# A change to a kernel

A Trainium2 kernel in raw Bass. Each change is traced through the code before it is run; then its result is given, and at the end why.

## The inputs

From the reference program:

~~~python
D_MODEL = 1024
BATCH = 1
SEQ = 256
DEPTH = 1
HEAD_DIM = 64
N_HEADS_DIL = 8
N_HEADS_MOBA = 8
N_HEADS_SELF = N_HEADS_DIL + N_HEADS_MOBA
DIL_WIDTH = N_HEADS_DIL * HEAD_DIM
MOBA_WIDTH = N_HEADS_MOBA * HEAD_DIM
MIX_WIDTH = DIL_WIDTH + MOBA_WIDTH
DILATION_PAIRS = ((128, 1), (512, 4), (2048, 16))
MOBA_BLOCK = 256
MOBA_TOPK = 3
MOBA_QCHUNK = 16
N_BUCKETS = 32
MAX_DISTANCE = 2048
N_MEM = 256
N_HEADS_MEM = 4
HEAD_DIM_MEM = D_MODEL // N_HEADS_MEM
D_FF = 2816
CONV_WIDTH = 3
EPS = 1e-6
NEG_INF = -1e30
DEPTH_2 = 2
CTX_LEN = 256
GRID_W = 64
NA_WIDTH = D_MODEL // 2
NA_HEADS = NA_WIDTH // HEAD_DIM
NA_WIN_ROWS = 8
NA_WIN_COLS = 16
NA_QCB = 16
NA_KCB = 32
RW_WIDTH = D_MODEL // 4
RW_HEADS = RW_WIDTH // HEAD_DIM
RW_DECAY_RANK = 64
RW_A_RANK = 64
RW_GATE_RANK = 128
RW_LORA = RW_DECAY_RANK + RW_A_RANK + RW_GATE_RANK
RW_IN = 3 * RW_WIDTH + 2 * RW_LORA
RW_GN_EPS = 64e-5
CV_WIDTH = D_MODEL // 4
CV_CONV_LEN = 31
MIX_WIDTH_2 = NA_WIDTH + RW_WIDTH + CV_WIDTH
def setup_inputs(seed=0):
    out = dict(first_inputs(seed))
    for name, value in second_inputs(seed + 1).items():
        if name != "x":
            out[name + "_2"] = value
    return out
def setup_inputs(seed=0):
    import zlib
    import numpy as np
    out = dict(_drawn_inputs(seed))
    spreads = {}
    factors = {'g_out_dil': 3.897,
     'g_out_moba': 4.06,
     'g_cross': 8.0,
     'g_mem': 8.0,
     'g_ffn': 3.938,
     'conv_b': 4.537,
     'norm1_g_2': 5.891,
     'norm2_g_2': 11.057,
     'na_rpb_2': 31.826,
     'rw_w2_2': 4.67,
     'rw_k_k_2': 43.776,
     'rw_k_a_2': 3.961,
     'rw_gn_g_2': 64.0,
     'rw_gn_b_2': 64.0,
     'cv_dw_b_2': 59.266,
     'cv_ln_g_2': 51.504,
     'cv_ln_b_2': 64.0,
     'final_g_2': 8.4}
    for name, (base, spread) in spreads.items():
        noise = np.random.default_rng([zlib.crc32(name.encode()), seed]).standard_normal(out[name].shape)
        drawn = base * np.exp(spread * noise) if base else spread * noise
        out[name] = jnp.asarray(drawn.astype(out[name].dtype))
    for name, factor in factors.items():
        out[name] = (out[name] * factor).astype(out[name].dtype)
    return out
~~~

## The kernel

This version passes the check below. Parts that the changes do not touch are left out, as marked.

~~~python
import math
from contextlib import ExitStack
import numpy as np
import concourse.bass as bass
from concourse import mybir
F32 = mybir.dt.float32
U32 = mybir.dt.uint32
ALU = mybir.AluOpType
ACT = mybir.ActivationFunctionType
AX_X = mybir.AxisListType.X
P = 128
SEQ = 256
T2 = 2 * SEQ
D = 1024
DT = D // P
# ... lines 16 to 18 left out
D_FF = 2816
D_FFE = 3584
# ... lines 21 to 26 left out
RW_WIDTH = 256
# ... lines 28 to 39 left out
CTX = slice(0, SEQ)
LAT = slice(SEQ, T2)
BOTH = slice(0, T2)
# ... lines 43 to 51 left out
def shape_tables():
    p = np.arange(P)
    tab = {}
# ... lines 55 to 64 left out
        tab[name] = m
# ... lines 66 to 71 left out
        before = (row < col) if d == 0 else (row > col)
# ... lines 73 to 99 left out
        self.sem, self.base = sem, 0
    def at(self, n):
        return self.base + n
# ... lines 103 to 111 left out
        at = 0
# ... lines 113 to 137 left out
        self.pr, self.first, self.n, self.layer = pr, first, n, layer
# ... lines 139 to 144 left out
        self.step = pr.counted("mod_sum_step")
        self.picked, self.added = pr.counted("mod_picks_set"), pr.counted("mod_rows_added")
        self.moved, self.turned = pr.counted("mod_rows_moved"), pr.counted("rows_turned")
        self.bank = None
# ... lines 149 to 195 left out
        nc, pr, half = self.pr.nc, self.pr, self.n // 2
# ... lines 197 to 220 left out
class Recurrence:
    def __init__(self, pr, zr, bm, km, pc, vtok, causal, levels, eye, ytok, first_out):
        self.pr, self.nc = pr, pr.nc
# ... lines 224 to 236 left out
        self.made, self.masked, self.picked, self.seeded = c("pairs_made"), c("pairs_masked"), c("level_picked"), c("xt_seeded")
# ... lines 238 to 430 left out
        S = self.pr.bank[6:8]
# ... lines 432 to 486 left out
    def scan_dve(self, dve, s):
        nc, W = self.nc, self.W[s % 2]
        DU = self.pr.bank[4]
        S = self.pr.bank[6:8]
        for c in range(2):
# ... lines 492 to 503 left out
            for d in range(2):
                both = self.state[:, 2 * d:2 * d + 2]
                nc.vector.tensor_tensor(both, S[d][:, 0:2 * P].rearrange("p (f n) -> p f n", f=2), both, ALU.add).then_inc(self.carried.sem, 1)
            dve.wait_ge(self.dready.sem, self.dready.at(n + 1))
            for d in range(2):
                both = self.state[:, 2 * d:2 * d + 2]
# ... lines 510 to 545 left out
class Projection:
    def __init__(self, pr, banks, groups, before):
        self.pr, self.nc, self.banks, self.before = pr, pr.nc, banks, before
        self.made = pr.counted("out_tile_made")
# ... lines 550 to 553 left out
        for g in groups:
# ... lines 555 to 558 left out
            for _ in range(n):
                pr.release.append((self.made.sem, self.made.at(len(self.tiles))))
        pr.taken = w
# ... lines 562 to 565 left out
    def tensor(self, pe):
        for t, (g, w, j, _, _) in enumerate(self.tiles):
# ... lines 568 to 585 left out
            last.then_inc(self.made.sem, 1)
            yield
    def vector(self, dve):
        yield
        for t, (_, _, _, engine, evac) in enumerate(self.tiles):
            if engine == "vector":
                dve.wait_ge(self.made.sem, self.made.at(t + 1))
                evac(dve, self.bank(t)).then_inc(self.emptied["vector"].sem, 1)
            yield
    def scalar(self, act):
        yield
        for t, (_, _, _, engine, evac) in enumerate(self.tiles):
            if engine == "scalar":
                act.wait_ge(self.made.sem, self.made.at(t + 1))
# ... lines 600 to 605 left out
class Preparation:
# ... lines 607 to 610 left out
        self.pr, self.nc, self.layer, self.n = pr, pr.nc, layer, n_phases
# ... lines 612 to 623 left out
        self.step = c("shift_step")
        self.lora, self.ranked, self.opened = c("lora_ready"), c("lora_summed"), c("lora_opened")
        self.granked, self.gated = c("gates_summed"), c("gates_moved")
        self.turned, self.vmoved = c("v_turned"), c("v_moved")
        self.chain, self.exps, self.ex = c("factor_step"), c("exponents_ready"), c("factor_exp")
        self.ksq, self.ksum, self.kinv, self.rooted = c("kk_squared"), c("kk_summed"), c("kk_inverted"), c("rows_rooted")
# ... lines 630 to 632 left out
    def take_products(self):
        ar, both = self.pr.arena, range(2)
# ... lines 635 to 641 left out
        self.kk, self.sq = self.sh[:, 8:10], self.zr[0][:, :, 0]
# ... lines 643 to 652 left out
    def shift_in(self, n):
        j = self.ORDER[n]
        def fn(act, bank):
            act.wait_ge(self.edged.sem, self.edged.at(2))
            if n >= self.PAD:
                act.wait_ge(self.step.sem, self.step.at(2 * (n - self.PAD + 1)))
# ... lines 659 to 687 left out
    def tensor(self, pe):
        nc, pr, sh, B = self.nc, self.pr, self.sh, self.B
# ... lines 690 to 692 left out
        for p in range(self.n):
            if p in self.RANK:
# ... lines 695 to 698 left out
                else:
                    pe.wait_ge(self.gated.sem, self.gated.at(1))
                    pe.wait_ge(self.vmoved.sem, self.vmoved.at(2))
# ... lines 702 to 713 left out
            if p == self.TURN:
                pe.wait_ge(self.step.sem, self.step.at(2 * 4))
# ... lines 716 to 721 left out
            if p == self.KEYSUM:
                pe.wait_ge(self.ksq.sem, self.ksq.at(1))
                for f in range(2):
                    nc.tensor.matmul(B[2 + f], pr.tab("headones"), self.sq[:, f], start=True, stop=True).then_inc(self.ksum.sem, 1)
# ... lines 726 to 732 left out
            if p == self.NORM:
                pe.wait_ge(self.tap.sem, self.tap.at(CV_LEN))
                pe.wait_ge(self.chain.sem, self.chain.at(self.marks["bonus"]))
                for f in range(2):
                    last = nc.tensor.matmul(B[0][:, 0:self.nt], pr.tab("ones"), self.o[:, f], start=f == 0, stop=f == 1)
# ... lines 738 to 741 left out
                    last = nc.tensor.matmul(B[1][:, 0:self.nt], pr.tab("ones"), self.tmp[:, f], start=f == 0, stop=f == 1)
                last.then_inc(self.cvsum.sem, 1)
            yield
    def scalar(self, act):
        nc, pr, sh, B = self.nc, self.pr, self.sh, self.B
        for _ in range(self.lead):
            yield
        for p in range(self.n):
            if p in self.LORA:
                d = self.LORA[p]
                act.wait_ge(self.step.sem, self.step.at(4 if d else 12))
# ... lines 753 to 767 left out
            if p == self.TURN:
                for i in range(2):
                    act.wait_ge(self.turned.sem, self.turned.at(i + 1))
                    nc.scalar.activation(self.vtok[:, 2 * i:2 * i + 2].rearrange("p t n -> p (t n)"), B[2 + i], ACT.Copy).then_inc(self.vmoved.sem, 1)
# ... lines 772 to 778 left out
            if p == self.KEYROOT:
                act.wait_ge(self.kinv.sem, self.kinv.at(1))
                nc.scalar.activation(self.sq, self.sq, ACT.Sqrt).then_inc(self.rooted.sem, 1)
# ... lines 782 to 797 left out
    def vector(self, dve, lin):
        nc, pr, sh, B, layer = self.nc, self.pr, self.sh, self.B, self.layer
# ... lines 800 to 804 left out
        def after(last):
            nonlocal n
            last.then_inc(self.chain.sem, 1)
            n += 1
            dve.wait_ge(self.chain.sem, self.chain.at(n))
        for _ in range(self.lead):
            yield
        for p in range(self.n):
            i = p - self.FIRST - 2
            if 0 <= i < 10:
# ... lines 815 to 817 left out
                nc.vector.scalar_tensor_tensor(s, self.pad[i % self.PAD][:, :, 0:SEQ], pr.col(f"mu_prev{layer}", j), s, ALU.mult, ALU.add).then_inc(self.step.sem, 1)
                dve.wait_ge(self.step.sem, self.step.at(2 * i + 1))
                nc.vector.scalar_tensor_tensor(s, self.pad[i % self.PAD][:, :, 2:SEQ + 2], pr.col(f"mu_next{layer}", j), s, ALU.mult, ALU.add).then_inc(self.step.sem, 1)
# ... lines 821 to 840 left out
            if p == self.KEYS:
                dve.wait_ge(self.step.sem, self.step.at(20))
# ... lines 843 to 846 left out
                nc.vector.tensor_tensor(self.sq, self.kk, self.kk, ALU.mult).then_inc(self.ksq.sem, 1)
            if p == self.KEYROOT:
# ... lines 849 to 852 left out
                nc.vector.reciprocal(self.sq, self.sq).then_inc(self.kinv.sem, 1)
# ... lines 854 to 861 left out
            if p == self.KEYNORM:
                dve.wait_ge(self.rooted.sem, self.rooted.at(1))
# ... lines 864 to 919 left out
        self.chain.count = n
class Linear:
    def __init__(self, pr, groups, loads=(), side=None, side_at=()):
        self.pr, self.nc, self.groups, self.loads, self.side = pr, pr.nc, groups, loads, side
        self.used, self.held, self.landed = pr.tile_used, pr.counted("held_group_made"), pr.counted("next_loads_landed")
        self.evs = {n: pr.counted(f"banks_emptied_by_{n}") for n in ("vector", "scalar")}
        self.first = t = pr.taken
        self.start, self.ends = [], []
        for g in groups:
            n = -(-g["rows"] // (TILE_K * P))
            if g.get("again"):
# ... lines 931 to 934 left out
        pr.taken = self.end = t
# ... lines 936 to 941 left out
    def kept(self, gi):
        return sum(1 for g in self.groups[:gi + 1] if g.get("held"))
    def wait_made(self, eng, gi):
        if self.groups[gi].get("held"):
# ... lines 946 to 948 left out
    def wait_emptied(self, eng, gi):
        for name in self.groups[gi]["evac"]:
            eng.wait_ge(self.evs[name].sem, self.evs[name].at(self.emptied(gi, name)))
# ... lines 952 to 956 left out
    def tensor(self, pe):
        nc, pr, groups, side = self.nc, self.pr, self.groups, self.side
        for gi, g in enumerate(groups):
            beside = g.get("beside", ())
            if gi >= 2:
                self.wait_emptied(pe, gi - 2)
            if gi >= 1:
                for norm in groups[gi - 1].get("beside", ()):
                    norm.taken(pe)
            total = g["rows"] // P
            passes = g.get("passes", (None,))
            for n_pass, tok in enumerate(passes):
                k0 = 0
                for i in range(self.start[gi], self.ends[gi]):
# ... lines 971 to 991 left out
                    if g.get("held"):
# ... lines 993 to 997 left out
                    for norm in beside:
                        if n_pass == 0 and norm.place == i - self.start[gi]:
                            if gi:
                                self.wait_emptied(pe, gi - 1)
                            norm.add_up(pe, self.banks(gi + 1)[norm.bank])
# ... lines 1003 to 1010 stand in the diff
        if self.side:
            self.side.load(pool)
    def vector(self, dve):
        side, groups = self.side, self.groups
        if side:
            side.set_picks(dve)
        for gi, g in enumerate(groups):
            for norm in g.get("beside", ()):
                norm.root_and_scale(dve, self.banks(gi + 1)[norm.bank])
            for s in self.sums[gi]:
# ... lines 1021 to 1026 stand in the diff
                    dve.wait_ge(self.evs["scalar"].sem, self.evs["scalar"].at(self.emptied(gi, "scalar")))
                g["evac"]["vector"](dve, self.banks(gi)).then_inc(self.evs["vector"].sem, 1)
            if "vector_then" in g:
                g["vector_then"](dve)
        if side:
            side.finish(dve, self.banks(len(groups))[1])
    def scalar(self, act):
        for dst, src in self.loads:
            act.dma_start(dst, src).then_inc(self.landed.sem, 16)
        for gi, g in enumerate(self.groups):
            for norm in g.get("beside", ()):
                norm.square(act, self.arrived(norm))
            for norm in g.get("beside", ()):
                norm.root_and_shift(act)
            if "scalar" in g["evac"]:
                self.wait_made(act, gi)
                if g.get("scalar_after_vector"):
# ... lines 1044 to 1047 left out
    def close(self):
# ... lines 1049 to 1051 left out
        for norm in [x for g in self.groups for x in g.get("beside", ())]:
# ... lines 1053 to 1058 left out
class Entry:
    def __init__(self, pr, layer, mod, gain, down, bank, mean, final):
        self.pr, self.nc, self.layer, self.mod, self.gain, self.down, self.bank, self.final = pr, pr.nc, layer, mod, gain, down, bank, final
        self.x, self.h = (lambda k: pr.xT[:, k, LAT]), (lambda k: pr.hT[:, k, LAT])
        self.n = 2 if final else 1
        self.sq = pr.arena.take("entry_squares", DT, self.n, SEQ)
# ... lines 1065 to 1071 stand in the diff
        nc, pr, mod, gain = self.nc, self.pr, self.mod, self.gain
        for n in range(2):
            for k in range(DT):
                last = nc.vector.tensor_scalar(gain[:, n, k, :], mod[:, (3 * n + 1) * DT + k, :], 1.0, pr.col(f"norm{n + 1}_g{self.layer}", k), ALU.add, ALU.mult)
        last.then_inc(self.made.sem, 1)
        dve.wait_ge(self.made.sem, self.made.at(1))
        if self.final:
            g = pr.cols("g_final", DT)
            nc.vector.tensor_tensor(self.both[:, 0], g, gain[:, 0, :, 0], ALU.mult).then_inc(self.made.sem, 1)
            nc.vector.tensor_tensor(self.both[:, 1], g, g, ALU.mult).then_inc(self.made.sem, 1)
            dve.wait_ge(self.made.sem, self.made.at(3))
    def wait_added(self, eng, k):
        d = self.down
        if k < 4:
            d.wait_emptied(eng, 0)
        elif k < 7:
            eng.wait_ge(self.added.sem, self.added.at(k - 3))
        else:
            d.wait_emptied(eng, len(d.groups) - 1)
    def square(self, act):
# ... lines 1092 to 1109 stand in the diff
        nc, mean, rstd, n = self.nc, self.mean, self.rstd, self.n
        dve.wait_ge(self.summed.sem, self.summed.at(1))
        nc.vector.tensor_scalar(mean, self.bank[:, 0:SEQ], 1.0 / D, EPS, ALU.mult, ALU.add).then_inc(self.step.sem, 1)
        dve.wait_ge(self.step.sem, self.step.at(1))
        if self.final:
            nc.vector.scalar_tensor_tensor(rstd, mean, EPS * D, self.bank[:, SEQ:2 * SEQ], ALU.mult, ALU.add).then_inc(self.step.sem, 1)
            dve.wait_ge(self.step.sem, self.step.at(2))
        nc.vector.reciprocal(rstd, rstd if self.final else mean).then_inc(self.step.sem, 1)
        dve.wait_ge(self.rooted.sem, self.rooted.at(1))
        for k in range(DT):
            scale = self.both[:, 0, k:k + 1] if self.final else self.gain[:, 0, k, 0:1]
            nc.vector.scalar_tensor_tensor(self.h(k), self.x(k), scale, rstd, ALU.mult, ALU.mult).then_inc(self.scaled.sem, 1)
        if self.final:
            nc.vector.reciprocal(mean, mean).then_inc(self.step.sem, 1)
    def root_and_shift(self, act):
        act.wait_ge(self.step.sem, self.step.at(self.n + 1))
        self.nc.scalar.activation(self.rstd, self.rstd, ACT.Sqrt, scale=float(D) if self.final else 1.0).then_inc(self.rooted.sem, 1)
        for k in range(DT):
            act.wait_ge(self.scaled.sem, self.scaled.at(k + 1))
            self.nc.scalar.activation(self.h(k), self.h(k), ACT.Identity, bias=self.mod[:, k, 0:1]).then_inc(self.shifted.sem, 1)
        if self.final:
            act.wait_ge(self.step.sem, self.step.at(4))
            self.nc.scalar.activation(self.mean, self.mean, ACT.Sqrt).then_inc(self.rooted.sem, 1)
    def norm_rows(self, dve):
        dve.wait_ge(self.scaled.sem, self.scaled.at(DT))
        dve.wait_ge(self.rooted.sem, self.rooted.at(2))
        for k in range(DT):
            self.nc.vector.scalar_tensor_tensor(self.x(k), self.x(k), self.pr.col("g_final", k), self.mean, ALU.mult, ALU.mult)
    def wait_scaled(self, pe, k):
# ... lines 1139 to 1155 stand in the diff
    def square(self, act, arrived):
# ... lines 1157 to 1171 stand in the diff
        nc.vector.reciprocal(rstd, rstd).then_inc(self.chain.sem, 1)
        dve.wait_ge(self.rooted.sem, self.at(self.rooted, 1))
        for k in range(self.n_tiles):
            nc.vector.scalar_tensor_tensor(self.dst(k), self.src(k), self.gain(k), rstd, ALU.mult, ALU.mult).then_inc(self.scaled.sem, 1)
    def root_and_shift(self, act):
        act.wait_ge(self.chain.sem, self.at(self.chain, 2))
        self.nc.scalar.activation(self.rstd, self.rstd, ACT.Sqrt).then_inc(self.rooted.sem, 1)
        if self.shift:
            for k in range(self.n_tiles):
                act.wait_ge(self.scaled.sem, self.at(self.scaled, k + 1))
                self.nc.scalar.activation(self.dst(k), self.dst(k), ACT.Identity, bias=self.shift(k)).then_inc(self.shifted.sem, 1)
    def wait_scaled(self, pe, k):
        q = self.shifted if self.shift else self.scaled
# ... lines 1185 to 1187 left out
            q.advance(n)
        if not self.freed:
            self.free()
    def free(self):
        self.pr.arena.free(f"norm{self.slot}_squares", f"norm{self.slot}_rstd")
# ... lines 1193 to 1199 stand in the diff
    def __init__(self, norms):
        self.norms = norms
    def wait_scaled(self, pe, k):
        n = self.norms[0].n_tiles
        self.norms[k // n].wait_scaled(pe, k % n)
class Program:
    def __init__(self, nc, ins, out, ctx):
        self.nc, self.ins, self.out, self.ctx = nc, ins, out, ctx
# ... lines 1208 to 1210 left out
        self.hT = self.sb("normed", [P, DT, T2])
# ... lines 1212 to 1215 left out
        self.bank = [ctx.enter_context(nc.psum_tensor(f"bank{i}", [P, 512], F32))[:, :] for i in range(8)]
        self.slot_full = [self.counted(f"slot{i}_full") for i in range(WEIGHT_SLOTS)]
        self.tile_used = self.counted("tile_used")
        self.weights, self.release = [], []
        self.issued = 0
        self.taken = 0
        self.small_at = 0
        self.vec = {}
    def sb(self, name, shape, dt=F32):
        return self.ctx.enter_context(self.nc.sbuf_tensor(name, shape, dt))
    def counted(self, name):
        if name not in self.counts:
            self.counts[name] = Counted(self.ctx.enter_context(self.nc.semaphore(name)))
        return self.counts[name]
    def tab(self, name):
        a, n = TABLE_AT[name]
        return self.table[:, a:a + n]
    def table_src(self, first, last=None):
# ... lines 1234 to 1247 left out
    def load_weights(self, sync):
        while self.issued < min(len(self.weights), self.taken + WEIGHT_SLOTS):
# ... lines 1250 to 1279 left out
    def head_attention(self, pairs, bias_in=None):
# ... lines 1281 to 1285 left out
        pr = self.arena.take("pr", 6, keys)
        pt = self.arena.take("pt", 4, keys)
        st = self.arena.take("st", 6, 4)
        ident = self.tab("ident")
        S, PT, O = self.bank[0:4], self.bank[4:6], self.bank[6:8]
# ... lines 1291 to 1430 left out
        pr = self.arena.take("pr", 2, keys)
# ... lines 1432 to 1434 left out
        S = self.bank[0:3]
# ... lines 1436 to 1550 left out
    def opening(self, specs, memT):
# ... lines 1552 to 1560 left out
        at, places = 0, []
# ... lines 1562 to 1575 left out
        diag = ar.take("diag", 2, P)
        dump = ar.take("squares", 2, D)
        tabs, rb = ar.take("buckets", 2, T2), ar.take("rel_bias", 16)
        lines, zero = ar.take("lines", 2, T2), ar.take("zero", 254)
        ident = self.tab("ident")
# ... lines 1581 to 1590 stand in the diff
            def _(act):
                act.dma_start(self.table[:, :], ins["tables"][:, 0:RESIDENT_COLS]).then_inc(consts.sem, 16)
                act.dma_start(tok[:, 0, 1], ins["x"][0, P:2 * P, :]).then_inc(xin.sem, 16)
                act.wait_ge(cleared.sem, cleared.at(1))
                for src, a, n in places[1::2]:
                    act.dma_start(rows[a % P:a % P + n, a // P, :], src).then_inc(vin_odd.sem, 16)
                act.wait_ge(xin.sem, xin.at(32))
                for t in range(2):
                    nc.scalar.activation(dump[:, t], tok[:, 0, t], ACT.Square, accum_out=st[:, t:t + 1]).then_inc(squared.sem, 1)
                act.wait_ge(chain.sem, chain.at(2))
                nc.scalar.activation(st[:, 4:6], st[:, 4:6], ACT.Sqrt).then_inc(rooted.sem, 1)
# ... lines 1602 to 1605 left out
                act.wait_ge(vmoved.sem, vmoved.at(1))
# ... lines 1607 to 1609 left out
            def _(sync):
# ... lines 1611 to 1617 left out
                for i in range(2):
                    sync.dma_start(self.bias_dram.ap()[8 * i:8 * i + 8, :], lines[0:8, i]).then_inc(stored.sem, 16)
                sync.wait_ge(stored.sem, stored.at(32))
# ... lines 1621 to 1632 left out
            def _(pe):
# ... lines 1634 to 1639 left out
                for t in range(2):
                    for b in range(2):
                        turn(self.bank[2 * t + b], tok[:, 0, t], b).then_inc(raw.sem, 1)
                pe.wait_ge(rawm.sem, rawm.at(1))
                pe.wait_ge(gin.sem, gin.at(16))
                nc.tensor.transpose(self.bank[0][:, 0:DT], grow[0:DT, :], ident[0:DT, 0:DT]).then_inc(gturned.sem, 1)
                for t in range(2):
                    pe.wait_ge(diagm.sem, diagm.at(t + 1))
                    for b in range(2):
# ... lines 1649 to 1651 left out
                        last.then_inc(normed.sem, 1)
                pe.wait_ge(cleared.sem, cleared.at(3))
                pe.wait_ge(bin_.sem, bin_.at(32))
                for i in range(2):
                    pe.wait_ge(rawm.sem, rawm.at(i + 2))
                    nc.tensor.matmul(self.bank[1 + i][0:8, :], rb[0:N_BUCKETS + 1, 8 * i:8 * i + 8], tabs[0:N_BUCKETS + 1, i], start=True, stop=True).then_inc(made.sem, 1)
                pe.wait_ge(vin.sem, vin.at(16 * len(places[0::2])))
                pe.wait_ge(vin_odd.sem, vin_odd.at(16 * len(places[1::2])))
                pe.wait_ge(rawm.sem, rawm.at(4))
                for g in range(groups):
                    last = nc.tensor.transpose(self.bank[3][:, g * P:(g + 1) * P], rows[:, g, :], ident)
                last.then_inc(vturned.sem, 1)
                pe.wait_ge(win.sem, win.at(32))
                for i in range(2):
                    for t in range(2):
                        for b in range(2):
                            q = 2 * t + b
                            if i == 0 and q == 0:
                                pe.wait_ge(gmoved.sem, gmoved.at(1))
                                pe.wait_ge(vmoved.sem, vmoved.at(1))
# ... lines 1672 to 1677 left out
            def _(dve):
# ... lines 1679 to 1681 left out
                dve.wait_ge(squared.sem, squared.at(2))
                nc.vector.tensor_scalar(st[:, 2:4], st[:, 0:2], 1.0 / D, EPS, ALU.mult, ALU.add).then_inc(chain.sem, 1)
                dve.wait_ge(chain.sem, chain.at(1))
                nc.vector.reciprocal(st[:, 4:6], st[:, 2:4]).then_inc(chain.sem, 1)
                for i in range(2):
                    dve.wait_ge(raw.sem, raw.at(i + 1))
                    t, b = i // 2, i % 2
                    nc.vector.tensor_copy(xT[:, 4 * b:4 * b + 4, SEQ + t * P:SEQ + (t + 1) * P],
                                          self.bank[i].rearrange("p (k n) -> p k n", k=4)).then_inc(rawm.sem, 1)
                dve.wait_ge(rooted.sem, rooted.at(1))
                for t in range(2):
                    nc.vector.tensor_scalar(diag[:, t], ident, st[:, 4 + t:5 + t], None, ALU.mult).then_inc(diagm.sem, 1)
                for i in range(2, 4):
                    dve.wait_ge(raw.sem, raw.at(i + 1))
                    t, b = i // 2, i % 2
                    nc.vector.tensor_copy(xT[:, 4 * b:4 * b + 4, SEQ + t * P:SEQ + (t + 1) * P],
                                          self.bank[i].rearrange("p (k n) -> p k n", k=4)).then_inc(rawm.sem, 1)
# ... lines 1699 to 1701 left out
                for i in range(4):
                    dve.wait_ge(normed.sem, normed.at(i + 1))
# ... lines 1704 to 1706 left out
                for i in range(2):
                    dve.wait_ge(made.sem, made.at(i + 1))
                    nc.vector.tensor_copy(lines[0:8, i], self.bank[1 + i][0:8, :]).then_inc(linem.sem, 1)
                dve.wait_ge(vturned.sem, vturned.at(1))
                nc.vector.tensor_copy(self.vectors, self.bank[3][:, 0:groups * P]).then_inc(vmoved.sem, 1)
                dve.wait_ge(vmoved.sem, vmoved.at(1))
                for l in range(2):
                    last = nc.vector.tensor_tensor(self.keep[:, 10 * l:10 * l + 10], self.cols(f"mu_prev{l}", 10), self.cols(f"mu_next{l}", 10), ALU.add)
                last.then_inc(kstep.sem, 1)
                dve.wait_ge(kstep.sem, kstep.at(1))
# ... lines 1717 to 1758 left out
    def block_one(self):
# ... lines 1760 to 1780 left out
        F = lambda rows, act, evac, **kw: dict(kind="F", rows=rows, act=act, evac=evac, **kw)
        T = lambda rows, act, evac, **kw: dict(kind="T", rows=rows, act=act, evac=evac, **kw)
        at = lambda a: (lambda j: a[:, j])
# ... lines 1784 to 1802 left out
        heads_norms = [Norm(self, n, lambda k, n=n: y[:, n * half_w + k], lambda k, n=n: h(n * half_w + k), lambda k, name=name: self.col(name, k), SEQ,
                            n_tiles=half_w, place=n, bank=2 + n) for n, name in enumerate(("g_out_dil", "g_out_moba"))]
# ... lines 1805 to 1915 left out
    def rwkv_out(self, layer, y, gate, bonus):
# ... lines 1917 to 1920 left out
        sq, sums = ar.take("sq", 2, nt * RW_WIDTH), ar.take("head_sums", 2, 3, n)
# ... lines 1922 to 1925 left out
        mean, centred, squared = self.counted("head_mean"), self.counted("head_centred"), self.counted("head_squared")
        var, rooted, normed = self.counted("head_var"), self.counted("rooted"), self.counted("head_normed")
        turned, gained, summed = self.counted("y_turned"), self.counted("head_gained"), self.counted("heads_gated")
        with nc.Block() as block:
            @block.vector
            def _(dve):
# ... lines 1932 to 1938 left out
                for d in range(2):
                    dve.wait_ge(squared.sem, squared.at(d + 1))
                    nc.vector.tensor_reduce(sums[:, d, 1], heads(sq[:, d]), AX_X, ALU.add).then_inc(var.sem, 1)
# ... lines 1942 to 1945 left out
                for d in range(2):
                    dve.wait_ge(rooted.sem, rooted.at(d + 1))
                    nc.vector.tensor_tensor(heads(rows[d]), heads(rows[d]), spread(sums[:, d, 2]), ALU.mult).then_inc(normed.sem, 1)
                out = self.hT[:, 4:6, tok]
                for d in range(2):
                    dve.wait_ge(gained.sem, gained.at(2 * d + 2))
                    x = o[:, 2 * d:2 * d + 2]
                    nc.vector.tensor_tensor(x, x, gate[d][:, :, tok], ALU.mult).then_inc(summed.sem, 1)
                    dve.wait_ge(summed.sem, summed.at(2 * d + 1))
                    nc.vector.tensor_tensor(out, bonus[:, :, tok] if d == 0 else out, x, ALU.add).then_inc(summed.sem, 1)
                    dve.wait_ge(summed.sem, summed.at(2 * d + 2))
            @block.tensor
            def _(pe):
                for d in range(2):
                    pe.wait_ge(normed.sem, normed.at(d + 1))
                    for f in range(2):
                        for t in range(nt):
                            last = nc.tensor.transpose(self.bank[2 * d + f][:, t * P:(t + 1) * P], y[:, d, t0 + t, f * P:(f + 1) * P], self.tab("ident"))
                        last.then_inc(turned.sem, 1)
            @block.scalar
            def _(act):
                for d in range(2):
                    act.wait_ge(centred.sem, centred.at(d + 1))
                    nc.scalar.activation(sq[:, d], rows[d], ACT.Square).then_inc(squared.sem, 1)
                for d in range(2):
                    act.wait_ge(var.sem, var.at(3 * d + 3))
                    nc.scalar.activation(sums[:, d, 2], sums[:, d, 1], ACT.Sqrt).then_inc(rooted.sem, 1)
                for i in range(4):
                    act.wait_ge(turned.sem, turned.at(i + 1))
                    nc.scalar.activation(o[:, i], self.bank[i][:, 0:nt * P], ACT.Identity, bias=self.col(f"gn_b{layer}", i % 2),
                                         scale=self.col(f"gn_g{layer}", i % 2)).then_inc(gained.sem, 1)
        for q, k in ((mean, 4), (centred, 2), (squared, 2), (var, 6), (rooted, 2), (normed, 2), (turned, 4), (gained, 4), (summed, 4)):
            q.advance(k)
        ar.free("sq", "head_sums", "o")
    def block_two(self, down):
        nc, ins, ar = self.nc, self.ins, self.arena
        xT, hT = self.xT, self.hT
        at = lambda a: (lambda j: a[:, j])
        mean = self.smallcols(SEQ)
        for layer in range(2):
            ctx = layer == 0
            seqs = [CTX, LAT] if ctx else [LAT]
            own = BOTH if ctx else LAT
            mod = self.mod[layer]
            gain = self.smallcols(32).rearrange("p (n k c) -> p n k c", n=2, c=2)
            ctx_norm = Norm(self, 0, lambda k: xT[:, k, CTX], lambda k: hT[:, k, CTX], lambda k: gain[:, 0, k, 1:2], SEQ,
                            shift=lambda k: mod[:, k, 1:2], made_by=None if ctx else (0, 1), place=1)
            down[-2 if ctx else -1]["beside"] = [ctx_norm]
            last = Linear(self, down)
            lin_banks, prep_banks = (self.bank[0:4], self.bank[4:8]) if ctx else (self.bank[4:8], self.bank[0:4])
            rw_tables, rw_loads = self.rwkv_loads(layer)
            lead = 4
# ... lines 1998 to 2007 stand in the diff
            v = ar.take("v", 4, 512)
            prep.take_products()
            n_own = own.stop - own.start
            h_all = lambda k: hT[:, k, :]
            h_own = lambda k: hT[:, k, own]
# ... lines 2013 to 2023 left out
            lin = Projection(self, lin_banks, [
                dict(kind="F", act=h_ctx, tiles=[("scalar", copied_in(qk[:, 4 + j, CTX])) for j in range(4)], needs=ctx_norm),
                dict(kind="F", act=h_own, needs=entry, tiles=[("scalar", prep.gate_in(f)) for f in range(2)]
                     + [("vector", prep.open_in(f)) for f in range(2)], order=(2, 3, 0, 1)),
                dict(kind="F", act=h_all, tiles=[("scalar", rw(i)) for i in (0, 1)]),
                dict(kind="F", act=h_all, tiles=[("scalar", rw(i)) for i in (2, 3, 4, 5)]),
                dict(kind="F", act=h_all, tiles=[("scalar", rw(i)) for i in (6, 7, 8, 9)]),
# ... lines 2031 to 2037 stand in the diff
                    entry.set_gains(dve)
                    last.vector(dve)
                    entry.root_and_scale(dve)
                    if entry.final:
                        entry.norm_rows(dve)
# ... lines 2043 to 2048 left out
                def _(act):
                    prep.load(act)
                    last.scalar(act)
                    entry.square(act)
                    entry.root_and_shift(act)
# ... lines 2054 to 2060 left out
            for part in (last, entry, lin, prep):
# ... lines 2062 to 2076 left out
            for seen, keys in ((CTX, CTX), (LAT, BOTH)):
                if seen == CTX and not ctx:
# ... lines 2079 to 2095 left out
            def gates(n, mod=mod):
                out = [(LAT, lambda t: mod[:, (3 * n + 2) * DT + t, 0:1])]
                if ctx:
                    out.insert(0, (CTX, lambda t: mod[:, (3 * n + 2) * DT + t, 1:2]))
                return out
            F = lambda rows, act, evac, **kw: dict(kind="F", rows=rows, act=act, evac=evac, **kw)
            step = n_own // 2
            parts = [slice(own.start + i * step, own.start + (i + 1) * step) for i in range(2)]
            stream = [int(i == 0 and ctx) for i in range(2)]
            norms = [Norm(self, i, lambda k, i=i: xT[:, k, parts[i]], lambda k, i=i: hT[:, k, parts[i]],
                          lambda k, i=i: gain[:, 1, k, stream[i]:stream[i] + 1], step,
                          shift=lambda k, i=i: mod[:, 3 * DT + k, stream[i]:stream[i] + 1], made_by=(0, 1 + i)) for i in range(2)]
            def mixed_part(i):
                return lambda k: hT[:, k, parts[i]] if k < 6 else conv[:, k - 6, i * step:(i + 1) * step]
# ... lines 2110 to 2114 left out
            if layer == 0:
# ... lines 2116 to 2131 left out
                both = gates(1)
                half = [lambda k, t=t: hidden[:, k, t] for t in (CTX, LAT)]
                down = [F(D_FF, at(hidden), {"vector": self.residual(0, BOTH, both)}), F(D_FF, half[0], {"vector": self.residual(1, CTX, both[0:1])}),
                        F(D_FF, half[1], {"vector": self.residual(1, LAT, both[1:2], self.counted("outputs_added"))})]
# ... lines 2136 to 2144 left out
        earlier, iota, items = ar.take("earlier", P), ar.take("iota", P), ar.take("items", MAX_ITEMS + 1, N_EXPERTS)
# ... lines 2146 to 2148 left out
    def experts(self, gate_column, norm, final_gain, router, earlier, iota, items):
        nc, ar, ins = self.nc, self.arena, self.ins
        hT, xT = self.hT, self.xT
        E, I = N_EXPERTS, MAX_ITEMS
# ... lines 2153 to 2172 left out
        down = [(k, 1) for k in range(n_single)] + [(k, 2) for k in range(n_single, D_FFE // P, 2)]
# ... lines 2174 to 2199 left out
        silu, mult, turned, moved = (self.counted(n) for n in ("gate_silu", "gate_times_up", "hidden_turned", "hidden_ready"))
# ... lines 2201 to 2217 left out
        with nc.Block() as block:
# ... lines 2219 to 2228 left out
            def _(pe):
# ... lines 2230 to 2245 left out
                nc.tensor.matmul(self.bank[2][:, 8:8 + E], self.tab("ones"), gt[:, 0, MS:MS + E], start=False, stop=True)
                nc.tensor.matmul(self.bank[2][:, 16:16 + E], self.tab("ones"), gt[:, 0, MS:MS + E], start=True, stop=False)
                nc.tensor.matmul(self.bank[2][:, 16:16 + E], self.tab("ones"), gt[:, 1, MS:MS + E], start=False, stop=True).then_inc(placed.sem, 1)
# ... lines 2249 to 2270 left out
            def _(dve):
# ... lines 2272 to 2277 left out
                both = (0, 1)
# ... lines 2279 to 2308 left out
                after(nc.vector.tensor_tensor_scan(sh[:, 3], self.tab("ones")[:, 0:E], sh[:, 2], 0.0, ALU.mult, ALU.add))
# ... lines 2310 to 2355 left out
        stored, squared, chain, rooted = self.counted("output_stored"), self.counted("squared"), self.counted("rstd_step"), self.counted("rooted")
        scatter_bank = lambda i, g, apart: (0, 1, 2, 7)[g] if apart and i else 3 + g
        with nc.Block() as block:
            @block.sync
            def _(sync):
# ... lines 2361 to 2374 left out
                final = expert_of(n_items - 1)
                for j in range(EXPERT_SLOTS, per):
                    load_tile(j, n_items - 1, final)
                for t in range(2):
                    for b in range(2):
                        sync.wait_ge(rowsm.sem, rowsm.at(2 * t + b + 1))
                        sync.dma_start(self.out[0, t * P:(t + 1) * P, 512 * b:512 * b + 512], out_rows[:, t, 512 * b:512 * b + 512]).then_inc(stored.sem, 16)
                sync.wait_ge(stored.sem, stored.at(64))
# ... lines 2383 to 2476 left out
            def _(act):
# ... lines 2478 to 2500 left out
                for i, (b, t) in enumerate(((0, 0), (0, 1), (1, 0), (1, 1))):
                    act.wait_ge(rows.sem, rows.at(i + 1))
                    nc.scalar.activation(dump[:, 2 * t + b], self.bank[3 + 2 * t + b], ACT.Square, accum_out=stat[:, t, b:b + 1]).then_inc(squared.sem, 1)
                for t in range(2):
                    act.wait_ge(chain.sem, chain.at(3 * t + 3))
                    nc.scalar.activation(stat[:, t, 5:6], stat[:, t, 4:5], ACT.Sqrt).then_inc(rooted.sem, 1)
            @block.vector
            def _(dve):
# ... lines 2509 to 2535 left out
                for t in range(2):
                    dve.wait_ge(squared.sem, squared.at(3 + t))
                    nc.vector.tensor_tensor(stat[:, t, 2:3], stat[:, t, 0:1], stat[:, t, 1:2], ALU.add).then_inc(chain.sem, 1)
                    dve.wait_ge(chain.sem, chain.at(3 * t + 1))
                    nc.vector.tensor_scalar(stat[:, t, 3:4], stat[:, t, 2:3], 1.0 / D, EPS, ALU.mult, ALU.add).then_inc(chain.sem, 1)
                    dve.wait_ge(chain.sem, chain.at(3 * t + 2))
                    nc.vector.reciprocal(stat[:, t, 4:5], stat[:, t, 3:4]).then_inc(chain.sem, 1)
# ... lines 2543 to 2547 left out
def vector_rows(ins):
    rows = lambda ap: ap.rearrange("(r p) -> r p", p=P)
    two = lambda ap: ap.rearrange("l (r p) -> (l r) p", p=P)
    both = lambda name: (f"{name}0", f"{name}1")
# ... lines 2552 to 2565 left out
def build(nc, ins, out):
    ctx = ExitStack()
    with ctx:
        pr = Program(nc, ins, out, ctx)
# ... lines 2570 to 2590 left out
        down = pr.block_one()
# ... lines 2592 to 2613 left out
~~~

## The check

Each version is built for the chip and then run in the instruction-level simulator with its race detector on. The run must end, and the outputs must be finite and agree with the reference within bounds. A version can fail by a data race, a semaphore race, a deadlock, NaN or inf, wrong values, a read of memory that it has not written, or a refusal by the build. The simulator fills memory that was never written with NaN and refuses most reads of bytes that still belong to an earlier tile.

## Change 1, to the kernel above

~~~diff
--- before.py
+++ after.py
@@ -1003,8 +1003,6 @@
                     if side and gi == len(groups) - 1 and i == self.ends[gi] - 2:
                         self.wait_emptied(pe, gi - 1)
                         side.add_rows(pe, self.banks(gi + 1)[0])
-                    if i - self.start[gi] in g.get("after_tile", ()):
-                        g["after_tile"][i - self.start[gi]](pe)
         if side:
             side.turn_rows(pe, self.banks(len(groups))[1])
     def gpsimd(self, pool):
@@ -1021,6 +1019,8 @@
                 side.sum_rows(dve, s)
             if side and gi == len(groups) - 1:
                 side.move_rows(dve, self.banks(gi + 1)[0])
+            if "vector_first" in g:
+                g["vector_first"](dve)
             if "vector" in g["evac"]:
                 self.wait_made(dve, gi)
                 if g.get("vector_after_scalar"):
@@ -1065,7 +1065,7 @@
         self.rstd, self.mean = pr.arena.take("entry_rstd", SEQ), mean
         c = pr.counted
         self.added, self.gained, self.made = c("outputs_added"), c("rows_squared"), c("small_vectors_made")
-        self.squared, self.summed, self.step, self.rooted, self.scaled, self.shifted = (c(x) for x in Norm.SIGNALS[1])
+        self.squared, self.summed, self.step, self.rooted, self.scaled, self.shifted, self.tiled = (c(x) for x in Norm.SIGNALS[1])
         if final:
             self.both = pr.smallcols(2 * DT).rearrange("p (n k) -> p n k", n=2)
     def set_gains(self, dve):
@@ -1092,18 +1092,23 @@
         for k in range(DT):
             self.wait_added(act, k)
             self.nc.scalar.activation(self.sq[:, k, 0], self.x(k), ACT.Square).then_inc(self.squared.sem, 1)
-    def square_gained(self, dve, ks):
+    def add_tiles(self, dve, ks):
+        nc = self.nc
+        if self.final:
+            for k in ks:
+                self.wait_added(dve, k)
+                nc.vector.scalar_tensor_tensor(self.sq[:, k, 1], self.x(k), self.both[:, 1, k:k + 1], self.x(k), ALU.mult, ALU.mult).then_inc(self.gained.sem, 1)
         for k in ks:
-            self.wait_added(dve, k)
-            self.nc.vector.scalar_tensor_tensor(self.sq[:, k, 1], self.x(k), self.both[:, 1, k:k + 1], self.x(k), ALU.mult, ALU.mult).then_inc(self.gained.sem, 1)
-    def add_up(self, pe, ks):
-        for k in ks:
-            pe.wait_ge(self.squared.sem, self.squared.at(k + 1))
+            dve.wait_ge(self.squared.sem, self.squared.at(k + 1))
             if self.final:
-                pe.wait_ge(self.gained.sem, self.gained.at(k + 1))
-            last = self.nc.tensor.matmul(self.bank[:, 0:self.n * SEQ], self.pr.tab("ones"), self.sq[:, k].rearrange("p n t -> p (n t)"), start=k == 0, stop=k == DT - 1)
-        if k == DT - 1:
-            last.then_inc(self.summed.sem, 1)
+                dve.wait_ge(self.gained.sem, self.gained.at(k + 1))
+            if k > 1:
+                dve.wait_ge(self.tiled.sem, self.tiled.at(k - 1))
+            if k:
+                nc.vector.tensor_tensor(self.sq[:, 0], self.sq[:, 0], self.sq[:, k], ALU.add).then_inc(self.tiled.sem, 1)
+    def add_up(self, pe):
+        pe.wait_ge(self.tiled.sem, self.tiled.at(DT - 1))
+        self.nc.tensor.matmul(self.bank[:, 0:self.n * SEQ], self.pr.tab("ones"), self.sq[:, 0].rearrange("p n t -> p (n t)"), start=True, stop=True).then_inc(self.summed.sem, 1)
     def taken(self, pe):
         pe.wait_ge(self.step.sem, self.step.at(self.n))
     def root_and_scale(self, dve):
@@ -1139,17 +1144,17 @@
         pe.wait_ge(self.shifted.sem, self.shifted.at(k + 1))
     def close(self):
         for q, n in ((self.added, 3), (self.squared, DT), (self.gained, DT * (self.n - 1)), (self.summed, 1), (self.step, 4 if self.final else 2),
-                     (self.rooted, self.n), (self.scaled, DT), (self.shifted, DT), (self.made, 3 if self.final else 1)):
+                     (self.rooted, self.n), (self.scaled, DT), (self.shifted, DT), (self.made, 3 if self.final else 1), (self.tiled, DT - 1)):
             q.advance(n)
 class Norm:
-    SIGNALS = [("squared", "squares_summed", "mean_ready", "rooted", "scaled", "shifted"),
-               ("next_squared", "next_squares_summed", "next_mean_ready", "next_rooted", "next_scaled", "next_shifted")]
+    SIGNALS = [("squared", "squares_summed", "mean_ready", "rooted", "scaled", "shifted", "squares_added"),
+               ("next_squared", "next_squares_summed", "next_mean_ready", "next_rooted", "next_scaled", "next_shifted", "next_squares_added")]
     def __init__(self, pr, n, src, dst, gain, tokens, n_tiles=DT, shift=None, made_by=None, place=0, bank=0, after=None):
         self.pr, self.nc, self.slot, self.src, self.dst, self.gain, self.shift = pr, pr.nc, n + 2 * bool(after), src, dst, gain, shift
         self.after = after
         self.tokens, self.n_tiles, self.made_by, self.place, self.bank = tokens, n_tiles, made_by, place, bank
         c = pr.counted
-        self.squared, self.summed, self.chain, self.rooted, self.scaled, self.shifted = (c(x) for x in self.SIGNALS[n])
+        self.squared, self.summed, self.chain, self.rooted, self.scaled, self.shifted, self.tiled = (c(x) for x in self.SIGNALS[n])
         self.sq = pr.arena.take(f"norm{self.slot}_squares", n_tiles, tokens)
         self.rstd = pr.arena.take(f"norm{self.slot}_rstd", tokens)
         self.freed = False
@@ -1157,15 +1162,20 @@
         for k in range(self.n_tiles):
             arrived(act, k)
             self.nc.scalar.activation(self.sq[:, k], self.src(k), ACT.Square).then_inc(self.squared.sem, 1)
+    def add_tiles(self, dve):
+        for k in range(1, self.n_tiles):
+            dve.wait_ge(self.squared.sem, self.at(self.squared, k + 1))
+            if k > 1:
+                dve.wait_ge(self.tiled.sem, self.at(self.tiled, k - 1))
+            self.nc.vector.tensor_tensor(self.sq[:, 0], self.sq[:, 0], self.sq[:, k], ALU.add).then_inc(self.tiled.sem, 1)
     def add_up(self, pe, bank):
-        for k in range(self.n_tiles):
-            pe.wait_ge(self.squared.sem, self.at(self.squared, k + 1))
-            last = self.nc.tensor.matmul(bank[:, 0:self.tokens], self.pr.tab("ones"), self.sq[:, k], start=k == 0, stop=k == self.n_tiles - 1)
-        last.then_inc(self.summed.sem, 1)
+        pe.wait_ge(self.tiled.sem, self.at(self.tiled, self.n_tiles - 1))
+        self.nc.tensor.matmul(bank[:, 0:self.tokens], self.pr.tab("ones"), self.sq[:, 0], start=True, stop=True).then_inc(self.summed.sem, 1)
     def taken(self, pe):
         pe.wait_ge(self.chain.sem, self.at(self.chain, 1))
     def root_and_scale(self, dve, bank):
         nc, rstd = self.nc, self.rstd
+        self.add_tiles(dve)
         dve.wait_ge(self.summed.sem, self.at(self.summed, 1))
         nc.vector.tensor_scalar(rstd, bank[:, 0:self.tokens], 1.0 / (self.n_tiles * P), EPS, ALU.mult, ALU.add).then_inc(self.chain.sem, 1)
         dve.wait_ge(self.chain.sem, self.at(self.chain, 1))
@@ -1193,7 +1203,7 @@
         self.freed = True
     def counts(self):
         return ((self.squared, self.n_tiles), (self.summed, 1), (self.chain, 2), (self.rooted, 1), (self.scaled, self.n_tiles),
-                     (self.shifted, self.n_tiles if self.shift else 0))
+                     (self.shifted, self.n_tiles if self.shift else 0), (self.tiled, self.n_tiles - 1))
     def at(self, q, n):
         return q.at(n + (dict(self.after.counts())[q] if self.after else 0))
 class MixedHeads:
@@ -1581,10 +1591,10 @@
         n_rpb = 2 * 8 * 15
         cleared, consts, xin, gin = (self.counted(n) for n in ("rows_cleared", "consts_landed", "x_landed", "gain_landed"))
         vin, vin_odd, win, bin_ = (self.counted(n) for n in ("vectors_landed", "odd_vectors_landed", "mem_ctx_landed", "buckets_landed"))
-        raw, rawm, normed, vturned = (self.counted(n) for n in ("rows_turned", "turned_moved", "x_normed", "vectors_turned"))
+        raw, rawm, normed, vturned = (self.counted(n) for n in ("rows_turned", "turned_moved", "squares_added", "vectors_turned"))
         gturned, gmoved, made, linem = (self.counted(n) for n in ("gain_turned", "gain_moved", "lines_made", "lines_moved"))
         wturned, wmoved, squared, chain = (self.counted(n) for n in ("mem_ctx_turned", "mem_ctx_moved", "rows_squared", "rstd_step"))
-        rooted, diagm, vmoved, kstep, stored = (self.counted(n) for n in ("rows_rooted", "diag_ready", "vectors_moved", "small_vectors_made", "lines_stored"))
+        rooted, diagm, vmoved, kstep, stored = (self.counted(n) for n in ("rows_rooted", "next_squares_added", "vectors_moved", "small_vectors_made", "lines_stored"))
         zstored, rstored = self.counted("zeros_stored"), self.counted("rpb_stored")
         with nc.Block() as block:
             @block.scalar
@@ -1998,10 +2008,8 @@
             prep = Preparation(self, layer, 26, prep_banks, seqs, lead)
             prep.tables, prep.loads = rw_tables[0:3], rw_loads
             entry = Entry(self, layer, mod, gain, last, lin_banks[3], mean, ctx)
-            down[-1]["after_tile"] = {3: lambda pe: entry.add_up(pe, range(4))}
-            if ctx:
-                down[0]["vector_then"] = lambda dve: entry.square_gained(dve, range(4))
-                down[1]["vector_then"] = lambda dve: entry.square_gained(dve, range(4, DT))
+            down[-1]["vector_first"] = lambda dve: entry.add_tiles(dve, range(4))
+            down[-1]["vector_then"] = lambda dve: entry.add_tiles(dve, range(4, DT))
             ctx_norm.free()
             ar.free("hidden", "entry_squares", "entry_rstd")
             qk = ar.take("qk", 8, T2)
@@ -2031,7 +2039,7 @@
                 dict(kind="F", act=h_own, tiles=[("scalar", scaled_in(j)) for j in range(4)]),
                 dict(kind="F", act=h_lat, tiles=[("scalar", copied_in(qk[:, 4 + j, LAT])) for j in range(4)]),
                 dict(kind="T", act=h_all, tiles=[("scalar", copied_in(v[:, t])) for t in range(4)])],
-                {1: lambda pe: entry.add_up(pe, range(4, DT)), 3: entry.taken})
+                {0: lambda pe: last.wait_emptied(pe, len(down) - 2), 1: entry.add_up, 3: entry.taken})
             with nc.Block() as block:
                 @block.vector
                 def _(dve):
~~~

### Trace

1. The hunks in order.
 - Linear.tensor loses the `after_tile` hook.
 - Linear.vector gains `vector_first`, placed before the vector evacuation.
 - Entry gains the semaphore `tiled` from `Norm.SIGNALS[1]`.
 - `square_gained` and the eight accumulating matmuls become `add_tiles` on VectorE, which sums in place into `sq[:, 0]`, plus one matmul.
 - Entry.close advances `tiled` by DT - 1.
 - Norm gets the same treatment: a seventh name, `add_tiles`, a single matmul in `add_up`, the call in `root_and_scale`, and the `counts` entry.
 - `opening` renames two semaphores to "squares_added" and "next_squares_added".
 - block_two replaces its hooks, and the Projection `before` dict gains key 0 while its key 1 changes.

2. Norm.add_tiles by hand, with n_tiles = 8.
 - k=1 waits squared 2, adds `sq[:,1]` into `sq[:,0]`, and tiled becomes 1.
 - k=2 waits squared 3 and tiled 1, so tiled becomes 2. k=5 waits squared 6 and tiled 4.
 - k=7 waits squared 8 and tiled 6, so tiled becomes 7. `add_up` waits for n_tiles - 1 = 7.
 - Is `sq[:,0]` ready at k=1? ScalarE is a strict FIFO, and squared 2 can only be met by both of the first two completions. Yes.
 - The Trainium skill's Vector page says the drain does not make a same-engine read-after-write safe. Each add from k=2 on waits for its predecessor's own completion increment, which closes that.

3. Entry.add_tiles is split in two.
 - `vector_first` covers k=0..3. k=0 only waits, k=1 adds without a tiled wait, k=2 waits tiled 1, and k=3 waits tiled 2 and leaves 3.
 - `vector_then` covers k=4..7. k=4 waits squared 5 and tiled 3; k=7 waits tiled 6 and leaves 7.
 - `pe.wait_ge(self.tiled.sem, self.tiled.at(DT - 1))` waits for 7, and close advances 7.
 - In the final case the gained half needs 4 and then 8 increments. Each add waits `gained.at(k + 1)`, and close advances DT * (2 - 1) = 8. The counts agree.

4. Shapes. `self.sq[:, 0]` and `self.sq[:, k]` are [128, n, 256]. The matmul moves n*256 = 512 or 256 fp32 columns, which is at most one PSUM bank. Both VectorE inputs are SBUF tiles starting at the same partition. The single matmul has start and stop true, so no accumulation bits are inherited. Legal.

5. Can `vector_first` deadlock at layer 0?
 - VectorE is in the last down group, before its evacuation, and waits squared 4. ScalarE runs `last.scalar(act)` and then `entry.square(act)`.
 - Squares 0..3 need only `d.wait_emptied(eng, 0)`, and group 0 is already evacuated.
 - ScalarE could be held at most by a scalar evacuation of the last group that itself waits on vector. The groups from block_one are left out. The removed hooks put tiles 0..3 after down[0] and the rest after down[1], which fits two groups. A scalar evacuation without `scalar_after_vector` needs only TensorE, which no longer stops for the entry inside that group.
 - Square 4 needs added 1, which comes from the evacuation following `vector_first`. Only `vector_then` needs square 4. No cycle.

6. Layer 1 has three groups: BOTH, CTX and LAT, all with vector evacuation only.
 - `ctx_norm` stands beside group 2. VectorE first runs its `root_and_scale`, then `vector_first`. ScalarE squares `ctx_norm`, roots and shifts it, and then squares the entry.
 - The shift waits scaled values that VectorE has already issued. The two use different SIGNALS rows, so no wait is met by the other's increments.

7. Two norms beside one group now carry a new dependency: TensorE's second `add_up` waits for VectorE to finish the first norm's `root_and_scale`.
 - ScalarE squares every norm before any root, so the first norm can complete once its own sum exists.
 - A cycle would need TensorE to take the norms in the other order. `heads_norms` uses places 0 and 1 in list order. The block_two pair both use place 0 and are taken in list order. VectorE uses the same order.
 - With `gi` above 0, TensorE at the place also waits for `gi - 1` to be emptied, after which VectorE enters this group. Closed for the printed norms.

8. Norms with `after`: `at` looks up `dict(self.after.counts())[q]`. `counts` now holds `tiled`, and `counted` returns one object per name, so the key exists. The offset is the earlier norm's n_tiles - 1, matching its increments.

9. PSUM after the early `add_up` is gone.
 - At layer 0 the entry bank is bank 3 and tile 0 of the projection starts in the banks 0..3. The lost ordering through squared is replaced by `{0: lambda pe: last.wait_emptied(pe, len(down) - 2)`.
 - At layer 1 that index is 1, which is the group before the last. The entry bank is bank 7 there.
 - At key 1 TensorE waits tiled 7. That follows square 8, which waits for the last group's evacuation, so the preparation banks are also free afterwards.
 - Key 3 keeps `entry.taken`, which waits for step n, the last read of the sum bank. How `before` is consumed is left out; keys 1 and 3 were already used.

10. SBUF reuse: "entry_squares" is freed at build time and `qk` and others are taken afterwards. Could tile 0 of the projection, made before `add_up`, be evacuated over squares VectorE still adds?
 - That tile is evacuated by ScalarE, which first runs `entry.root_and_shift(act)`. Its step wait follows summed, which follows tiled 7.
 - VectorE evacuations come after `entry.root_and_scale(dve)` on VectorE, and that waits summed.
 - For a Norm, whatever is ordered after summed is ordered after every add. Closed.

11. `self.both` is written in `set_gains`, with a wait for made 3, before `last.vector(dve)`. The moved reads in `vector_first` therefore see finished data.

12. The opening's renames. `normed` receives 4 increments and `diagm` receives 2. No Norm instruction is printed in that block, so no wait there can be met by another use. Across blocks, the bases must be advanced by 4 and 2. Those advance lines are left out, and if they omitted these variables the first later tiled wait would pass early. The variables keep their names, so an advance list naming them still works. This stays the one open item.

13. Removed `after_tile`: the printed code registers it only in block_two, and that registration is removed. `square_gained` has no printed caller left.

14. Weighing. Counts, bank handover and memory reuse all close on printed lines. The riskiest new access is the in-place add into `sq[:, 0]`, followed by TensorE's read. It is closed by `pe.wait_ge(self.tiled.sem, ...)` and the per-add tiled waits. The remaining risk is the unseen advance of the two renamed semaphores and unseen norm callers. The forecast is a pass.

Verdict before the run: it passes the check (chance of passing: 83 in 100).

### Result

The version passed the check. It also gave the right result on a Trainium2 chip.

## Why change 1 passed

A near version failed with a data race:

~~~text
PsumBankConflict: PSUM bank conflict (core 0): PE WRITE(bank0) and the earlier DVE READ(bank0) both use PSUM bank 0, partitions 0-31, and nothing orders them: the earlier instruction is DVE instruction #690 and engine PE is only synchronized with DVE instructions through #682.
Prior Instruction I-3365 : DVE TensorTensor wait:S[tile_used]>=62 out=[dt.float32@residual_set+256:[[4096, 128], [1, 256]]] in=[dt.float32@bank0_set:[[512, 128], [1, 256]], dt.float32@residual_set+256:[[4096, 128], [1, 256]]] op=AluOpType.add 
[cut]
~~~

From that version to this one:

~~~diff
--- before.py
+++ after.py
@@ -2040,5 +2040,5 @@
                 dict(kind="F", act=h_lat, tiles=[("scalar", copied_in(qk[:, 4 + j, LAT])) for j in range(4)]),
                 dict(kind="T", act=h_all, tiles=[("scalar", copied_in(v[:, t])) for t in range(4)])],
-                {1: entry.add_up, 3: entry.taken})
+                {0: lambda pe: last.wait_emptied(pe, len(down) - 2), 1: entry.add_up, 3: entry.taken})
             with nc.Block() as block:
                 @block.vector
~~~

At layer 0 `lin_banks` is `self.bank[0:4]`, so without the key 0 wait the projection may write bank 0 while VectorE is still adding `down[0]`'s result from it. `Linear.tensor` waits for group `gi - 2` before group `gi`, which with two groups (the number that the removed hooks on `down[0]` and `down[1]` imply; block_one's list is left out) never covers `down[0]`. `ctx_norm` stands beside `down[-2]`, group 0, where `if gi:` skips its wait.

In the old kernel the hook `entry.add_up(pe, range(4))` supplied the order. It waited for `squared`, and ScalarE squares tile 0 only after `d.wait_emptied(eng, 0)`. The change moves the adds to VectorE and leaves TensorE a single matmul under key 1, so this wait goes too.

The near version lacked only key 0. Its message reports PE WRITE(bank0) unordered against a DVE TensorTensor with op add reading bank 0 into `residual_set`: instruction #690, with PE synchronized only through #682. That the read is `down[0]`'s evacuation at layer 0 is likely; the message names no layer.

`{0: lambda pe: last.wait_emptied(pe, len(down) - 2)` restores the order directly: index 0 at layer 0, index 1 at layer 1. At layer 1 `ctx_norm` stands beside group 2 and already waits for group 1. The rule, that two engines on one bank and quadrant must be ordered, comes from the message and the Trainium skill's PSUM page.

The trace in hindsight. The forecast was right. Step 9 decided it: it named the ordering lost with `squared` and the key 0 wait that replaces it. It did not say why nothing else covers `down[0]` at layer 0, namely the `gi >= 2` and `if gi:` guards.

Step 7 rested on left-out lines for where the block_two pair stands beside the groups. Step 9 left open how `before` is consumed, step 5 inferred layer 0's two groups, and step 12 left the advances open. The result shows no failure from any of these in the simulator, and the chip's right result agrees.

To carry over. When a change moves work off TensorE and so removes its semaphore waits, list which PSUM bank handovers those waits also ordered, and find for the next writer of each bank a wait that still covers the last evacuation.
